# A change to a kernel

A Trainium2 kernel in raw Bass. Each change is traced through the code before it is run; then its result is given, and at the end why.

## The inputs

From the reference program:

~~~python
D_MODEL = 1024
BATCH = 1
SEQ = 256
DEPTH = 1
D_MIX = D_MODEL
D_LRU = D_MIX // 2
D_ATTN = D_MIX - D_LRU
N_LRU_BLOCKS = 8
LRU_BLOCK = D_LRU // N_LRU_BLOCKS
CONV_WIDTH = 4
LRU_C = 8.0
N_HEADS = 8
HEAD_DIM = D_ATTN // N_HEADS
MOBA_BLOCK = 256
MOBA_TOPK = 3
Q_CHUNK = 32
REL_BUCKETS = 32
REL_MAX_DIST = 128
N_GROUPS = 4
EXPERTS_PER_GROUP = 8
N_EXPERTS = N_GROUPS * EXPERTS_PER_GROUP
EXPERT_TOPK = 2
D_EXPERT = 256
MOE_ROWS = 128
LN_EPS = 1e-5
DEEPNORM_ALPHA = (2.0 * DEPTH) ** 0.25
DEEPNORM_BETA = (8.0 * DEPTH) ** -0.25
N_MOD = 6
D_IN_PROJ = 2 * D_LRU + 3 * D_ATTN
DEPTH_2 = 4
N_MIXERS = 3
N_SUB = 3
NORM_EPS = 1e-6
D_FF = 2816
MACARON_W = 0.5
N_A = (DEPTH_2 + 2) // 3
N_B = (DEPTH_2 + 1) // 3
N_C = DEPTH_2 // 3
N_A_VRES = max(N_A - 1, 0)
RW_HEAD = 64
RW_HEADS = D_MODEL // RW_HEAD
RW_DECAY_LORA = max(32, int(round(1.8 * D_MODEL ** 0.5 / 32)) * 32)
RW_AAA_LORA = max(32, int(round(1.8 * D_MODEL ** 0.5 / 32)) * 32)
RW_GN_EPS = 64e-5
MB_GROUPS = 8
def setup_inputs(seed=0):
    out = dict(first_inputs(seed))
    for name, value in second_inputs(seed + 1).items():
        if name != "x":
            out[name + "_2"] = value
    return out
def setup_inputs(seed=0):
    import zlib
    import numpy as np
    out = dict(_drawn_inputs(seed))
    spreads = {}
    factors = {'b_ada': 3.141,
     'conv_b': 7.651,
     'w_gate_a': 2.778,
     'b_gate_a': 8.0,
     'b_gate_x': 8.0,
     'norm_lru_g': 8.0,
     'norm_attn_g': 8.0,
     'b_router_group': 8.0,
     'b_router_expert': 26.595,
     'rw_w1_2': 8.0,
     'rw_w2_2': 8.0,
     'rw_a0_2': 6.151,
     'rw_k_k_2': 3.685,
     'rw_k_a_2': 3.339,
     'rw_ln_w_2': 5.434,
     'rw_ln_b_2': 8.0,
     'rw_v0_2': 64.0,
     'rw_v1_2': 21.52,
     'mb_conv_b_2': 7.457,
     'mb_D_2': 3.614,
     'mb_norm_g_2': 4.056,
     'sw_q_norm_2': 8.0,
     'sw_k_norm_2': 8.0,
     'sw_sinks_2': 64.0,
     'rw_v2_2': 8.0}
    for name, (base, spread) in spreads.items():
        noise = np.random.default_rng([zlib.crc32(name.encode()), seed]).standard_normal(out[name].shape)
        drawn = base * np.exp(spread * noise) if base else spread * noise
        out[name] = jnp.asarray(drawn.astype(out[name].dtype))
    for name, factor in factors.items():
        out[name] = (out[name] * factor).astype(out[name].dtype)
    return out
~~~

## The kernel

This version passes the check below. Parts that the changes do not touch are left out, as marked.

~~~python
from contextlib import ExitStack
import numpy as np
import concourse.bass as bass
from concourse import mybir
P = 128
SEQ = 256
D = 1024
KC = D // P
D_LRU, D_ATTN = 512, 512
HEADS_A, HEAD = 8, 64
REL_BUCKETS, REL_MAX_DIST = 32, 128
N_GROUPS, PER_GROUP = 4, 8
# ... lines 13 to 39 left out
def rows_padded(w):
    out = np.zeros((P, w.shape[1]), w.dtype)
# ... lines 42 to 104 left out
def weight_arrays(inp):
# ... lines 106 to 114 left out
    for key in ("gate_a", "gate_x"):
        w = np.zeros((P, D_LRU // P, P), np.float32)
# ... lines 117 to 169 left out
def column_array(inp):
    place, total = column_plan()
    out = np.zeros((P, total), np.float32)
# ... lines 173 to 203 left out
def const_plan():
    sizes = [("ident", P), ("ones", P), ("heads", P), ("below", HALF), ("above", LEVELS * HALF), ("strict", HALF), ("eye", HALF),
             ("causal", 2 * P), ("zeros", P), ("slide", 2 * RW_HEADS - 2),
# ... lines 207 to 212 left out
def const_array():
    place, total = const_plan()
    out = np.zeros((P, total), np.float32)
# ... lines 216 to 231 left out
    slide = np.zeros((P, 2 * RW_HEADS - 2))
# ... lines 233 to 235 left out
    band = np.zeros((P, 2, SEQ), np.float32)
# ... lines 237 to 246 left out
    hot = np.zeros((REL_BUCKETS + 1, 2 * SEQ), np.float32)
# ... lines 248 to 254 left out
        self.before = 0
# ... lines 256 to 261 left out
class Core:
    def __init__(self, nc, stream, cols_dram, consts_dram, place, fill):
# ... lines 264 to 287 left out
        self.zeros = nc.alloc_sbuf_tensor("zeros_split", [P, 4 * P], mybir.dt.float32r)
# ... lines 289 to 292 left out
        self.psum = nc.alloc_psum_tensor("banks", [P, 8, 512], F32)
# ... lines 294 to 301 left out
    def weight_slots(self, i):
        return [self.bufs_split[:, i, 0:D], self.bufs_split[:, i, D:2 * D], self.w_spare[:]]
    def const(self, name):
        at, n = const_plan()[0][name]
        return self.consts[:, at:at + n]
    def load_const(self, sync, name, dst):
        at, n = const_plan()[0][name]
        s = self.event("constant_loaded")
        sync.dma_start(dst, self.consts_dram[:, at:at + n]).then_inc(s.sem, s.count(16))
        sync.wait_ge(s.sem, s.made)
    def col(self, name):
        at, n = column_plan()[0][name]
        return self.cols[:, at:at + n]
    def event(self, name):
        if name not in self.names:
            self.names[name] = Event(self.nc, name)
        return self.names[name]
    def end_stage(self):
        for s in self.names.values():
            s.before = s.made
    def load_ahead(self, sync, upto_key, upto=0, after=None):
        if upto_key:
            upto = min(len(self.fill), self.place[upto_key][0] + SLOTS)
        for u in range(self.loaded_units, upto):
            if u >= SLOTS:
                sync.wait_ge(self.freed.sem, u - SLOTS + 1)
            n = self.fill[u]
            sync.dma_start(self.ring[:, u % SLOTS, 0:n], self.stream[u, :, 0:n])\
                .then_inc(self.loaded[u % SLOTS].sem, self.loaded[u % SLOTS].count(16))
            if after:
                after(u - SLOTS)
        self.loaded_units = max(self.loaded_units, upto)
    def weights(self, pe, key):
        unit, at, n, _ = self.place[key]
        pe.wait_ge(self.loaded[unit % SLOTS].sem, 16 * (unit // SLOTS + 1))
        return self.ring[:, unit % SLOTS, at:at + n]
    def used(self, pe, key, instruction, done=None):
        last_of_unit = self.place[key][3]
        if done:
            instruction.then_inc(done.sem, done.count(1))
            if last_of_unit:
                pe.wait_ge(done.sem, done.made)
                pe.nop().then_inc(self.freed.sem, self.freed.count(1))
        elif last_of_unit:
            instruction.then_inc(self.freed.sem, self.freed.count(1))
    def project(self, pe, key, rhs, out, done=None, kcs=KC, m=P, arrived=None):
        w = self.weights(pe, key).rearrange("p (k m) -> p k m", k=kcs)
        for k in range(kcs):
            if arrived:
                pe.wait_ge(arrived.sem, arrived.at(k + 1))
            last = pe.matmul(out, w[:, k, :], rhs(k), start=(k == 0), stop=(k == kcs - 1))
        self.used(pe, key, last, done)
def weight_high(core, act, b, key, slots, done):
    high = core.event("w_high")
    unit, at, n, _ = core.place[key]
    act.wait_ge(core.loaded[unit % SLOTS].sem, 16 * (unit // SLOTS + 1))
    if b >= len(slots):
        act.wait_ge(done.sem, done.at(b - len(slots) + 1))
    act.activation(slots[b % len(slots)], core.ring[:, unit % SLOTS, at:at + n], ACT.Copy).then_inc(high.sem, high.count(1))
def weight_low(core, dve, b, key, slots):
    high, low = core.event("w_high"), core.event("w_low")
    unit, at, n, _ = core.place[key]
    dve.wait_ge(high.sem, high.at(b + 1))
    dve.tensor_tensor(core.ring_split[unit % SLOTS][:, at:at + n], core.ring[:, unit % SLOTS, at:at + n],
                      slots[b % len(slots)].bitcast(F32), ALU.subtract).then_inc(low.sem, low.count(1))
def weight_parts(core, b, key, slots, kcs=KC):
    unit, at, n, _ = core.place[key]
    return [w.rearrange("p (k m) -> p k m", k=kcs) for w in (slots[b % len(slots)], core.ring_split[unit % SLOTS][:, at:at + n])]
def three_products(pe, out, w, x, start, stop):
    (w_high, w_low), (x_high, x_low) = w, x
    pe.matmul(out, w_high, x_high, start=start, stop=False, skip_group_check=True)
    pe.matmul(out, w_high, x_low, start=False, stop=False, skip_group_check=True)
    return pe.matmul(out, w_low, x_high, start=False, stop=stop, skip_group_check=True)
def project_split(core, pe, b, key, slots, x, out, done, kcs=KC):
    low = core.event("w_low")
    w = weight_parts(core, b, key, slots, kcs)
    pe.wait_ge(low.sem, low.at(b + 1))
    for k in range(kcs):
        last = three_products(pe, out, [part[:, k, :] for part in w], [part[:, k, :] for part in x], k == 0, k == kcs - 1)
    core.used(pe, key, last, done)
# ... lines 382 to 388 stand in the diff
            pe.wait_ge(arrived.sem, arrived.at(k // per + 1))
        for b in range(2):
            last = three_products(pe, bank[:, b * SEQ:(b + 1) * SEQ], [part[:, k, :] for part in w[b]], [part[:, k, :] for part in x],
                                  False, k == kcs - 1)
            if k == kcs - 1:
                core.used(pe, keys[b], last, done)
def split_low(core, dve, out, rows, high, shift, c, arrived, lowered):
    dve.wait_ge(arrived.sem, arrived.at(c + 1))
    dve.scalar_tensor_tensor(out[:, c, :], rows[:, c, :], shift[:, c:c + 1], high[:, c, :].bitcast(F32), ALU.add, ALU.subtract)\
        .then_inc(lowered.sem, lowered.count(1))
def chain(core, eng, name):
    s = core.event(f"{name}_step")
    def link(instruction):
        instruction.then_inc(s.sem, s.count(1))
        eng.wait_ge(s.sem, s.made)
        return instruction
    return link
def setup_stage(core, x_in):
    with core.nc.Block() as block:
        @block.sync
        def _(sync):
            s = core.event("setup_loaded")
            sync.dma_start(core.consts[:], core.consts_dram[:, 0:const_plan()[0]["band"][0]]).then_inc(s.sem, s.count(16))
            sync.dma_start(core.cols[:], core.cols_dram).then_inc(s.sem, s.count(16))
            sync.dma_start(core.x[:], x_in.rearrange("(c p) t -> p c t", p=P)).then_inc(s.sem, s.count(16))
            sync.wait_ge(s.sem, s.at(48))
    core.end_stage()
def store_stage(core, out):
    with core.nc.Block() as block:
        @block.sync
        def _(sync):
            s = core.event("stored")
            sync.dma_start(out.rearrange("(c p) t -> p c t", p=P), core.x[:]).then_inc(s.sem, s.count(16))
            sync.wait_ge(s.sem, s.at(16))
    core.end_stage()
def ada_quarter(core, dve, q, slot, c_row, into):
    done = core.event("ada_step")
    w = slot[:, q * D:(q + 1) * D]
    dve.tensor_tensor_reduce(w, w, c_row, 1.0, 0.0, ALU.mult, ALU.add, into).then_inc(done.sem, 1)
FIRST_HALVES, SECOND_HALVES = 4, 4
def first_ada_stage(core, cent, squares):
    slots = [core.bufs[:, 4 + 2 * q:6 + 2 * q, :].rearrange("p b n -> p (b n)") for q in range(3)]
    c_row = core.bufs[:, 3, D:2 * D]
    table = core.small[:, 0:HEADS_A]
    rows = [core.bufs[:, q, :] for q in range(2)]
    buckets = core.bufs[:, 2, 0:2 * SEQ]
    bank = lambda h: core.psum[:, 4 + h % 4, :]
    with core.nc.Block() as block:
        summed, mean_spread, centered, squared, square_sums, root_spread = (core.event(n) for n in (
            "x_summed", "x_spread", "centered", "squared", "square_sum", "spread"))
        c_loaded, silu_ready, step = core.event("c_loaded"), core.event("c_silu"), core.event("ada_step")
        loaded = [core.event(f"ada_loaded{q}") for q in range(3)]
        table_ready, buckets_loaded, distances, copied, stored = (
            core.event(n) for n in ("table", "buckets_loaded", "distances", "rows_copied", "rows_stored"))
        @block.sync
        def _(sync):
            sync.dma_start(c_row, core.c_rows[0:1, :].to_broadcast([P, D])).then_inc(c_loaded.sem, c_loaded.count(16))
            at, n = const_plan()[0]["buckets"]
            sync.dma_start(buckets, core.consts_dram[:, at:at + n]).then_inc(buckets_loaded.sem, buckets_loaded.count(16))
            sync.wait_ge(table_ready.sem, table_ready.at(1))
            sync.dma_start(table[0:REL_BUCKETS, :], core.rel_bias).then_inc(table_ready.sem, table_ready.count(16))
            for k in range(FIRST_HALVES):
                if k >= 3:
                    sync.wait_ge(step.sem, step.at(4 * (k - 2)))
                sync.dma_start(slots[k % 3], core.ada[k, :, :]).then_inc(loaded[k % 3].sem, loaded[k % 3].count(16))
            for q in range(2):
                sync.wait_ge(copied.sem, copied.at(4 * q + 4))
                sync.dma_start(core.scratch[:, 4 * q:4 * q + 4, :], rows[q].rearrange("p (h j) -> p h j", h=4))\
                    .then_inc(stored.sem, stored.count(16))
            core.load_ahead(sync, None, SLOTS - 1)
            sync.wait_ge(stored.sem, stored.at(32))
        @block.scalar
        def _(act):
            act.wait_ge(c_loaded.sem, c_loaded.at(16))
            act.activation(c_row, c_row, ACT.Silu).then_inc(silu_ready.sem, silu_ready.count(1))
            act.activation(core.zeros[:].rearrange("p (a t) -> p a t", t=P), core.const("zeros").unsqueeze(1).to_broadcast([P, 4, P]), ACT.Copy)
            center_on_scalar(core, act, cent, squares, centered, squared)
            root_of_tokens(core, act)
            for h in range(HEADS_A):
                act.wait_ge(distances.sem, distances.at(h + 1))
                act.activation(rows[h // 4][:, (h % 4) * 512:(h % 4 + 1) * 512], bank(h), ACT.Copy)\
                    .then_inc(copied.sem, copied.count(1))
        @block.tensor
        def _(pe):
            meaned, inverse = core.event("token_mean"), core.event("inverse")
            token_sums(core, pe, core.x, 0, None, summed)
            pe.wait_ge(meaned.sem, meaned.at(1))
            spread_tokens(core, pe, 0, MEAN_BANK, mean_spread)
            token_sums(core, pe, squares, 0, squared, square_sums, per=2)
            pe.wait_ge(inverse.sem, inverse.at(1))
            spread_tokens(core, pe, 2, ROOT_BANK, root_spread)
            pe.wait_ge(table_ready.sem, table_ready.at(17))
            pe.wait_ge(buckets_loaded.sem, buckets_loaded.at(16))
            for h in range(HEADS_A):
                if h >= 4:
                    pe.wait_ge(copied.sem, copied.at(h - 3))
                pe.matmul(bank(h), table[0:REL_BUCKETS + 1, h:h + 1].to_broadcast([REL_BUCKETS + 1, P]),
                          buckets[0:REL_BUCKETS + 1, :], start=True, stop=True).then_inc(distances.sem, distances.count(1))
        @block.vector
        def _(dve):
            dve.memset(table[0:REL_BUCKETS + 1, :], 1.0).then_inc(table_ready.sem, table_ready.count(1))
            dve.wait_ge(summed.sem, summed.at(1))
            mean_of_tokens(core, dve, 0)
            dve.wait_ge(mean_spread.sem, mean_spread.at(1))
            center_on_vector(core, dve, cent, core.x, centered)
            dve.wait_ge(square_sums.sem, square_sums.at(1))
            inverse_root_of_tokens(core, dve, 0, float(D), LN_EPS)
            dve.wait_ge(silu_ready.sem, silu_ready.at(1))
            for k in range(FIRST_HALVES):
                dve.wait_ge(loaded[k % 3].sem, loaded[k % 3].at(16 * (k // 3 + 1)))
                for q in range(4):
                    ada_quarter(core, dve, q, slots[k % 3], c_row, core.mod_sums[:, 4 * k + q:4 * k + q + 1])
            dve.wait_ge(step.sem, step.at(4 * FIRST_HALVES))
            n = 4 * FIRST_HALVES
            link = chain(core, dve, "dve")
            link(dve.tensor_tensor(core.mod[:, 0:n], core.mod_sums[:, 0:n], core.col("b_ada")[:, 0:n], ALU.add))
            dve.tensor_scalar(core.gain[:], core.mod[:, KC:2 * KC], 1.0, None, ALU.add)
# ... lines 506 to 514 stand in the diff
                             start=(c == first), stop=(c == first + n - 1))
    last.then_inc(summed.sem, summed.count(1))
def spread_tokens(core, pe, column, bank, spread, at=0):
    for t in range(2):
        last = pe.matmul(core.psum[:, bank, at + t * P:at + (t + 1) * P],
                         core.by_token[:, column + t:column + t + 1].to_broadcast([P, P]), core.const("ident"),
                         start=True, stop=True)
    last.then_inc(spread.sem, spread.count(1))
def root_of_tokens(core, act, turn=0, n=2):
    scaled, rooted = core.event("scaled"), core.event("rooted")
    act.wait_ge(scaled.sem, scaled.at(turn + 1))
    act.activation(core.by_token[:, 2:2 + n], core.by_token[:, 2:2 + n], ACT.Sqrt).then_inc(rooted.sem, rooted.count(1))
def inverse_root_of_tokens(core, dve, bank, count, eps, turn=0, n=2):
    scaled, rooted, inverse = core.event("scaled"), core.event("rooted"), core.event("inverse")
    dve.tensor_scalar(core.by_token[:, 2:2 + n], core.psum[:, bank:bank + n, 0], 1.0 / count, eps, ALU.mult, ALU.add)\
        .then_inc(scaled.sem, scaled.count(1))
    dve.wait_ge(rooted.sem, rooted.at(turn + 1))
    dve.reciprocal(core.by_token[:, 2:2 + n], core.by_token[:, 2:2 + n]).then_inc(inverse.sem, inverse.count(1))
def mean_of_tokens(core, dve, bank):
    meaned = core.event("token_mean")
    dve.tensor_scalar(core.by_token[:, 0:2], core.psum[:, bank:bank + 2, 0], -1.0 / D, None, ALU.mult)\
        .then_inc(meaned.sem, meaned.count(1))
class NextNorm:
    def __init__(self, core, kind, squares, bank, eps=NORM_EPS, turn=0):
        self.core, self.kind, self.squares, self.bank, self.eps, self.turn = core, kind, squares, bank, eps, turn
        self.ready, self.squared, self.summed, self.spread = (core.event(n) for n in ("x_ready", "x_squared", "x_summed", "x_spread"))
    def on_tensor(self, pe):
# ... lines 542 to 555 stand in the diff
    def on_scalar(self, act):
        if self.kind == "root":
            for c in range(KC):
                self.square(act, c)
            root_of_tokens(self.core, act, self.turn)
    def on_vector(self, dve):
        dve.wait_ge(self.summed.sem, self.summed.at(1))
        if self.kind == "mean":
            mean_of_tokens(self.core, dve, self.bank)
        else:
            inverse_root_of_tokens(self.core, dve, self.bank, float(D), self.eps, self.turn)
def apply_root(core, dve, out, rows, gain, c):
    applied = core.event("norm_applied")
    dve.scalar_tensor_tensor(out[:, c, :], rows[:, c, :], gain[:, c:c + 1], core.psum[:, ROOT_BANK, 0:SEQ], ALU.mult, ALU.mult)\
        .then_inc(applied.sem, applied.count(1))
def apply_shift(core, act, out, rows, shift, c, shifted):
    applied = core.event("norm_applied")
    act.wait_ge(applied.sem, applied.at(c + 1))
    act.activation(out[:, c, :], rows[:, c, :], ACT.Identity, bias=shift[:, c:c + 1]).then_inc(shifted.sem, shifted.count(1))
def center_on_vector(core, dve, cent, src, centered):
    mean = core.psum[:, MEAN_BANK, 0:SEQ].unsqueeze(1).to_broadcast([P, 2, SEQ])
    for c in range(0, KC, 2):
        dve.tensor_tensor(cent[:, c:c + 2, :], src[:, c:c + 2, :], mean, ALU.add).then_inc(centered.sem, centered.count(1))
def center_on_scalar(core, act, cent, squares, centered, squared):
    for c in range(0, KC, 2):
        act.wait_ge(centered.sem, centered.at(c // 2 + 1))
        act.activation(squares[:, c:c + 2, :], cent[:, c:c + 2, :], ACT.Square).then_inc(squared.sem, squared.count(1))
def center_stage(core, cent, squares, gain, shift, dst, pre=None, then=None):
    with core.nc.Block() as block:
        centered, squared, summed, spread, shifted = (
            core.event(n) for n in ("centered", "squared", "square_sum", "spread", "x_ready"))
        after = NextNorm(core, then, squares, 6, turn=1) if then else None
        @block.tensor
        def _(pe):
            inverse = core.event("inverse")
            token_sums(core, pe, squares, 4, squared, summed, per=2)
            pe.wait_ge(inverse.sem, inverse.at(1))
            spread_tokens(core, pe, 2, ROOT_BANK, spread)
            if after:
                after.on_tensor(pe)
        @block.scalar
        def _(act):
            center_on_scalar(core, act, cent, squares, centered, squared)
            root_of_tokens(core, act)
            for c in range(KC):
                apply_shift(core, act, dst, cent, shift, c, shifted)
                if c and then == "root":
                    after.square(act, c - 1)
            if then == "root":
                after.square(act, KC - 1)
                root_of_tokens(core, act, turn=1)
        @block.vector
        def _(dve):
            link = chain(core, dve, "dve")
            center_on_vector(core, dve, cent, core.x, centered)
            if pre:
                pre(dve, link)
            dve.wait_ge(summed.sem, summed.at(1))
            inverse_root_of_tokens(core, dve, 4, float(D), LN_EPS)
            dve.wait_ge(spread.sem, spread.at(1))
            for c in range(KC):
                apply_root(core, dve, cent, cent, gain, c)
            if after:
                after.on_vector(dve)
    core.end_stage()
def pair_norm_stage(core, rows, squares, gains):
    n = KC // 2
    with core.nc.Block() as block:
        squared, summed, spread = (core.event(x) for x in ("squared", "square_sum", "spread"))
        @block.tensor
        def _(pe):
            inverse = core.event("inverse")
            token_sums(core, pe, squares, 4, squared, summed, n=n)
            token_sums(core, pe, squares, 6, squared, summed, n=n, first=n)
            pe.wait_ge(inverse.sem, inverse.at(1))
            for q in range(2):
                spread_tokens(core, pe, 2 + 2 * q, ROOT_BANK, spread, at=q * SEQ)
        @block.scalar
        def _(act):
            for c in range(KC):
                act.activation(squares[:, c, :], rows[:, c, :], ACT.Square).then_inc(squared.sem, squared.count(1))
            root_of_tokens(core, act, n=4)
        @block.vector
        def _(dve):
            dve.wait_ge(summed.sem, summed.at(2))
# ... lines 641 to 646 left out
def glu_stage(core, key, n, src, residual, gates=None, ada=None, shift=None, early=0, pre=None, then=None, next_key=None):
# ... lines 648 to 655 left out
    after = NextNorm(core, then, core.buf(6), 0) if then else None
    next_early = 2 if next_key else 0
    with nc.Block() as block:
# ... lines 659 to 677 left out
        def in_turns(eng, unit, turn_end=None):
            for first, last, with_ada in ((0, ada_turns, True), (ada_turns, turns, False)):
                if first < last:
                    with eng.Fori(first, last) as turn:
# ... lines 682 to 699 left out
        def _(pe):
            def three(out, w, x, start, stop):
                pe.matmul(out, w(0), x(0), start=start, stop=False, skip_group_check=True)
                pe.matmul(out, w(0), x(1), start=False, stop=False, skip_group_check=True)
                return pe.matmul(out, w(1), x(0), start=False, stop=stop, skip_group_check=True)
# ... lines 705 to 714 left out
            def first_up_products():
                pe.matmul(core.psum[:, 0, :], core.zeros[:, 0:P], core.zeros[:], start=True, stop=True)
# ... lines 717 to 744 left out
            for b in range(4):
                pe.matmul(core.psum[:, 4 + b, :], core.zeros[:, 0:P], core.zeros[:], start=True, stop=True)
# ... lines 747 to 850 left out
        def _(dve):
            ready = act_done if gates is None else gated
# ... lines 853 to 856 left out
            def product(j, at):
                dve.wait_ge(ready.sem, ready.at(at))
# ... lines 859 to 938 left out
            for c in range(KC):
# ... lines 940 to 942 left out
                if after:
                    added.then_inc(after.ready.sem, after.ready.count(1))
# ... lines 945 to 965 left out
def first_projection_stage(core, rows, shift, raw, xc, y_act, qk, v_tok):
# ... lines 967 to 970 left out
    with core.nc.Block() as block:
        projected, raw_copied, u_high, u_low, convolved, summed = (
# ... lines 973 to 1089 left out
        bank = lambda g: core.psum[:, 2 * g:2 * g + 2, :].rearrange("p b (c t) -> p (b c) t", t=SEQ)
# ... lines 1091 to 1142 left out
def attention_stage(core, heads, q, k, v, bias, out, s_buf, p_buf, pt_buf, sinks=None):
# ... lines 1144 to 1146 left out
    bank = lambda n, h: core.psum[:, 2 * n + h % 2, :].rearrange("p (a t) -> p a t", a=2)
# ... lines 1148 to 1240 left out
def first_output_stage(core, merged, residual, pre, c_row):
    y = core.psum[:, 0:4, :].rearrange("p b (c t) -> p (b c) t", t=SEQ)
    after = NextNorm(core, "mean", None, 4)
    slots = [core.bufs[:, 4 + 2 * q:6 + 2 * q, :].rearrange("p b n -> p (b n)") for q in range(2)]
    first, count = FIRST_HALVES + SECOND_HALVES, 12 - FIRST_HALVES - SECOND_HALVES
    with core.nc.Block() as block:
# ... lines 1247 to 1249 left out
        def _(sync):
            for k in range(count):
                if k >= 2:
                    sync.wait_ge(step.sem, step.at(4 * (k - 1)))
                sync.dma_start(slots[k % 2], core.ada[first + k, :, :]).then_inc(ada_loaded[k % 2].sem, ada_loaded[k % 2].count(16))
# ... lines 1255 to 1261 left out
        def _(dve):
            link = chain(core, dve, "dve")
            pre(dve, link)
            for k in range(count):
                dve.wait_ge(ada_loaded[k % 2].sem, ada_loaded[k % 2].at(16 * (k // 2 + 1)))
                for q in range(4):
                    at = 4 * (first + k) + q
# ... lines 1269 to 1271 left out
            dve.tensor_tensor(core.mod[:, 4 * first:6 * KC], core.mod_sums[:, 4 * first:6 * KC], core.col("b_ada")[:, 4 * first:6 * KC], ALU.add)
            for c in range(KC):
                if c % 2 == 0:
                    dve.wait_ge(projected.sem, projected.at(c + 2))
                residual(dve, y, c).then_inc(after.ready.sem, after.ready.count(1))
            after.on_vector(dve)
    core.end_stage()
def output_stage(core, key, n, rows, high, low, slots, residual, pre, next_key=None):
    y = core.psum[:, 0:4, :].rearrange("p b (c t) -> p (b c) t", t=SEQ)
    after = NextNorm(core, "root", core.buf(9), 4)
# ... lines 1282 to 1285 left out
    with core.nc.Block() as block:
# ... lines 1287 to 1293 left out
        def _(pe):
            project_first_pair(core, pe, keys[0:2], slots, (high, low), core.psum[:, 0, :], u_low, projected, kcs=n, per=2)
# ... lines 1296 to 1312 left out
        def _(dve):
# ... lines 1314 to 1326 left out
            for c in range(KC):
                if c % 2 == 0:
                    dve.wait_ge(projected.sem, projected.at(c + 2))
                residual(dve, y, c).then_inc(after.ready.sem, after.ready.count(1))
# ... lines 1331 to 1442 left out
    rows = lambda x, h: x[HEAD * (h % 2):HEAD * (h % 2) + HEAD, h // 2, :]
# ... lines 1444 to 1462 left out
def head_rms_stage(core, x, n, gains, squares, roots):
    banks = core.psum[:, 0:8, :].rearrange("p b (c t) -> p (b c) t", t=SEQ)
    with core.nc.Block() as block:
        squared, summed, scaled, rooted = (core.event(s) for s in ("squared", "square_sum", "scaled", "rooted"))
        @block.scalar
        def _(act):
            for c in range(n):
                act.activation(squares[:, c, :], x[:, c, :], ACT.Square).then_inc(squared.sem, squared.count(1))
# ... lines 1471 to 1473 left out
        def _(pe):
            for c in range(n):
                pe.wait_ge(squared.sem, squared.at(c + 1))
                last = pe.matmul(banks[:, c, :], core.const("heads"), squares[:, c, :], start=True, stop=True)
            last.then_inc(summed.sem, summed.count(1))
        @block.vector
        def _(dve):
            link = chain(core, dve, "dve")
            dve.wait_ge(summed.sem, summed.at(1))
# ... lines 1483 to 1563 left out
    rows = lambda x, c, h: x[HEAD * (h % 2):HEAD * (h % 2) + HEAD, c, :]
# ... lines 1565 to 1574 left out
def rwkv_projection_stage(core, jobs, h, dx, xs, after=None):
# ... lines 1576 to 1788 left out
def value_mix_stage(core, v, gate, first, v_first):
    with core.nc.Block() as block:
        read = core.event("v_first_read")
        @block.sync
        def _(sync):
            sync.dma_start(first, v_first).then_inc(read.sem, read.count(16))
        @block.vector
        def _(dve):
            link = chain(core, dve, "dve")
            dve.wait_ge(read.sem, read.at(16))
            link(dve.tensor_tensor(first, first, v, ALU.subtract))
            link(dve.tensor_tensor(first, first, gate, ALU.mult))
            link(dve.tensor_tensor(v, v, first, ALU.add))
# ... lines 1802 to 1893 left out
def rwkv_chunk_stage(core, r, k, v, a, b, level_bufs, solve_buf, wide):
# ... lines 1895 to 1903 left out
    scaled = core.state[:, 1, :].rearrange("p (c m) -> p c m", m=HEAD)
    bank = lambda q: core.psum[:, q, :]
    zeros = core.zeros
# ... lines 1907 to 1915 left out
    with core.nc.Block() as block:
# ... lines 1917 to 1921 left out
        wait = lambda eng, name, count: eng.wait_ge(sig[name].sem, sig[name].at(count))
        done = lambda instruction, name: instruction.then_inc(sig[name].sem, sig[name].count(1))
        @block.tensor
        def _(pe):
# ... lines 1926 to 1957 left out
            def products_with_k(n, part):
# ... lines 1959 to 1964 left out
                first = (5, 2)[part]
                for h in range(4 * part, 4 * part + 4):
                    at = (h // 2 - 2 * part) * SEQ
                    last = pe.matmul(bank(first + h % 2)[:, at:at + SEQ], rows(k, n, h), a_and_r(n, h), start=True, stop=True)
# ... lines 1969 to 1975 left out
            def c_products(n):
# ... lines 1977 to 1982 left out
                if ck:
                    for parity in range(2):
                        pe.matmul(bank(4 + parity)[:, 0:4 * HEAD], zeros[:, 0:P], zeros[:, 0:4 * HEAD], start=True, stop=True)
                    for h in range(8):
                        pe.matmul(out(h), rows(a, n, h), scaled[HEAD * (h % 2):HEAD * (h % 2) + HEAD, 4 * g + h // 2, :],
                                  start=False, stop=False, skip_group_check=True)
                for h in range(8):
                    last = pe.matmul(out(h), ak_t[:, h, :], tok[:, 2, h // 2, (h % 2) * HEAD:(h % 2 + 1) * HEAD],
                                     start=not ck, stop=True, skip_group_check=True)
# ... lines 1992 to 2009 left out
            def y_products(n):
# ... lines 2011 to 2015 left out
                if ck:
                    pe.matmul(bank(2), zeros[:, 0:P], zeros[:], start=True, stop=True)
                    for h in range(8):
                        pe.matmul(out(h), scaled[half(h), 4 * g + h // 2, :], rows(r, n, h), start=False, stop=False,
                                  skip_group_check=True)
                for h in range(8):
                    pe.matmul(out(h), tok[:, 2, h // 2, half(h)], rk_t[:, h, :], start=not ck, stop=False, skip_group_check=True)
                    last = pe.matmul(out(h), u_[:, h, :], rb_t[:, h, :], start=False, stop=True, skip_group_check=True)
# ... lines 2024 to 2156 left out
        def _(dve):
# ... lines 2158 to 2176 left out
            def k_copies(n, part):
                wait(dve, "k_products", 2 * n + part + 1)
                first, heads = (5, 2)[part], slice(4 * part, 4 * part + 4)
                banks = core.psum[:, first:first + 2, :].rearrange("p b (c a t) -> p c b a t", c=2, a=2)
# ... lines 2181 to 2246 left out
def rwkv_norm_stage(core, n, y, cent, tmp, bonus, g, out):
    flat = lambda x: x.rearrange("p c t -> p (c t)")
    sums = lambda q: core.psum[:, 4 * q:4 * q + 4, :].rearrange("p b t -> p (b t)")
    with core.nc.Block() as block:
        mean, centered, squared, summed, scaled, rooted, inverse, spread = (
            core.event(x) for x in ("mean_sum", "centered", "squared", "square_sum", "scaled", "rooted", "inverse", "spread"))
        by_head, head_sums = core.rstd[0:RW_HEADS, :], core.psum[0:RW_HEADS, 4, 0:SEQ]
        @block.tensor
        def _(pe):
# ... lines 2256 to 2258 left out
            pe.wait_ge(squared.sem, squared.at(1))
            sum_heads(core, pe, head_sums, tmp).then_inc(summed.sem, summed.count(1))
# ... lines 2261 to 2263 left out
        def _(act):
            act.wait_ge(centered.sem, centered.at(1))
            act.activation(flat(tmp), flat(cent), ACT.Square).then_inc(squared.sem, squared.count(1))
# ... lines 2267 to 2269 left out
        def _(dve):
# ... lines 2271 to 2274 left out
            dve.wait_ge(summed.sem, summed.at(1))
# ... lines 2276 to 2415 left out
    rows = lambda q: work[0:H, q * SEQ:(q + 1) * SEQ]
# ... lines 2417 to 2478 left out
        rows = core.psum[:, 1:3, :].rearrange("p b (h a t) -> p (b h) a t", h=2, a=2)
# ... lines 2480 to 2572 left out
def group_rms_stage(core, y, squares, roots):
    sums = core.psum[:, 0:4, :].rearrange("p b (g t) -> p (b g) t", t=SEQ)
    with core.nc.Block() as block:
        squared, summed, scaled, rooted = (core.event(s) for s in ("squared", "square_sum", "scaled", "rooted"))
        @block.scalar
        def _(act):
            for g in range(MB_GROUPS):
                act.activation(squares[:, 2 * g:2 * g + 2, :], y[:, 2 * g:2 * g + 2, :], ACT.Square)\
                    .then_inc(squared.sem, squared.count(1))
# ... lines 2582 to 2584 left out
        def _(pe):
            for g in range(MB_GROUPS):
                pe.wait_ge(squared.sem, squared.at(g + 1))
                for c in range(2):
                    last = pe.matmul(sums[:, g, :], core.const("ones"), squares[:, 2 * g + c, :], start=(c == 0), stop=(c == 1))
            last.then_inc(summed.sem, summed.count(1))
        @block.vector
        def _(dve):
            link = chain(core, dve, "dve")
            dve.wait_ge(summed.sem, summed.at(1))
# ... lines 2595 to 2622 left out
def layer_ffn(core, i, s, early, next_key=None):
# ... lines 2624 to 2636 left out
    layer_ffn(core, i, 0, early=2 if i else 0)
    (rwkv, mamba, window_attention)[i % 3](core, i)
    layer_ffn(core, i, 1, early=0 if i % 3 == 1 else 3, next_key=f"ffn{i + 1}0" if i + 1 < DEPTH_2 else None)
def build(nc, place, fill, parts, stream, ada, c_rows, cols, consts, rel_bias, x_in, out):
    core = Core(nc, stream, cols, consts, place, fill)
    core.rel_bias, core.ada = rel_bias, ada
    core.c_rows = c_rows
    core.gates = nc.dram_tensor("gate_rows", (N_EXPERTS, SEQ), F32, kind="Internal").ap()
    core.scratch = nc.dram_tensor("bias_rows", (P, HEADS_A, 2 * SEQ), F32, kind="Internal").ap()
    core.v_first = nc.dram_tensor("v_first", (P, KC, SEQ), F32, kind="Internal").ap()
    setup_stage(core, x_in)
    if "first" in parts:
# ... lines 2649 to 2653 left out
PARTS = ("first", "L0", "L1", "L2", "L3")
def kernel(**inputs):
# ... lines 2656 to 2659 left out
    stream = np.zeros((len(fill), P, UNIT), np.float32)
    weights = weight_arrays(inp)
    for key, (unit, at, n, _) in place.items():
# ... lines 2663 to 2679 left out
~~~

## The check

Each version is built for the chip and then run in the instruction-level simulator with its race detector on. The run must end, and the outputs must be finite and agree with the reference within bounds. A version can fail by a data race, a semaphore race, a deadlock, NaN or inf, wrong values, a read of memory that it has not written, or a refusal by the build. The simulator fills memory that was never written with NaN and refuses most reads of bytes that still belong to an earlier tile. The race detector takes semaphore waits and drains, with what follows from them, as order. Queue order serves between TensorE's matmuls and transposes, except in the row-tile case below; on another engine it does not order a compute instruction's write after an earlier compute instruction's read, whatever the distance. It also counts as data races, when nothing orders them, two engines on one PSUM bank and 32-partition quadrant, reads included; two matmuls from different row tiles of one tiling mode into one bank and quadrant; and two Pool instructions in which different Q7 cores both read or both write the same 16 partitions, the cores being counted from each operand's start partition. A wait on an engine's compute instruction covers its earlier compute instructions. Most reads of SBUF or PSUM bytes last written under another tensor's name are refused, padding included.

## Change 1, to the kernel above

~~~diff
--- before.py
+++ after.py
@@ -382,7 +382,8 @@
 def project_first_pair(core, pe, keys, slots, x, bank, arrived, done, kcs=KC, per=1):
     low = core.event("w_low")
     w = [weight_parts(core, b, key, slots, kcs) for b, key in enumerate(keys)]
-    pe.matmul(bank, core.zeros[:, 0:P], core.zeros[:], start=True, stop=True)
+    for _ in range(10):
+        pe.matmul(bank, core.zeros[:, 0:P], core.zeros[:], start=True, stop=True)
     pe.wait_ge(low.sem, low.at(2))
     for k in range(kcs):
         if k % per == 0:
@@ -506,9 +507,13 @@
             step.made += 4 * FIRST_HALVES
     core.end_stage()
 MEAN_BANK, ROOT_BANK = 2, 3
-def token_sums(core, pe, rows, bank, arrived, summed, n=KC, per=1, first=0):
+def zero_products(core, pe, bank, n):
+    for _ in range(n):
+        pe.matmul(core.psum[:, bank, SEQ:2 * SEQ], core.zeros[:, 0:P], core.zeros[:, 0:SEQ], start=False, stop=True, skip_group_check=True)
+def token_sums(core, pe, rows, bank, arrived, summed, n=KC, per=1, first=0, filled=0):
     for c in range(first, first + n):
         if arrived and c % per == 0:
+            zero_products(core, pe, (bank + 2) % 8, filled)
             pe.wait_ge(arrived.sem, arrived.at(c // per + 1))
         for t in range(2):
             last = pe.matmul(core.psum[:, bank + t, 0:1], rows[:, c, t * P:(t + 1) * P], core.const("ones")[:, 0:1],
@@ -542,14 +547,16 @@
         core = self.core
         if self.kind == "mean":
             meaned = core.event("token_mean")
-            token_sums(core, pe, core.x, self.bank, self.ready, self.summed)
+            token_sums(core, pe, core.x, self.bank, self.ready, self.summed, filled=1)
             pe.wait_ge(meaned.sem, meaned.at(1))
             spread_tokens(core, pe, 0, MEAN_BANK, self.spread)
         else:
             inverse = core.event("inverse")
-            token_sums(core, pe, self.squares, self.bank, self.squared, self.summed)
+            token_sums(core, pe, self.squares, self.bank, self.squared, self.summed, filled=1)
+            zero_products(core, pe, (self.bank + 2) % 8, 6)
             pe.wait_ge(inverse.sem, inverse.at(self.turn + 1))
             spread_tokens(core, pe, 2, ROOT_BANK, self.spread)
+            zero_products(core, pe, (self.bank + 2) % 8, 4)
     def square(self, act, c):
         act.wait_ge(self.ready.sem, self.ready.at(c + 1))
         act.activation(self.squares[:, c, :], self.core.x[:, c, :], ACT.Square).then_inc(self.squared.sem, self.squared.count(1))
~~~

### Trace

1. Inventory.
- Hunk 1, `project_first_pair`: the zero matmul into `bank` is issued ten times, each `start=True`. Its callers include `output_stage`, with bank 0.
- Hunk 2: new `zero_products` writes `core.psum[:, bank, SEQ:2 * SEQ]` from `core.zeros`, `start=False`. `token_sums` gets `filled=0` and calls it on bank `(bank + 2) % 8` before each arrival wait.
- Hunk 3: `NextNorm.on_tensor` passes `filled=1`. The root kind also issues 6 products before the `inverse` wait and 4 after `spread_tokens`.
- No semaphore, shape or SBUF allocation changes.

2. Do ten openings in hunk 1 change the sums? Each computes zeros.T @ zeros over 512 columns with `start=True`, clears the bank's bits, writes 0.0 and sets all 512 column bits. The tenth leaves what the single one left. The data products follow with start `False`, so they add onto 0.0. All ten precede `pe.wait_ge(low.sem, low.at(2))`, as the single one did, and nothing of this stage is in the bank yet. They are full-array matmuls on one queue, and the PSUM page of the Trainium skill says PSUM writes land in issue order. The sums are unchanged.

3. Are the new operands legal? `core.zeros` is `[P, 4 * P]` float32r. The stationary slice is 128 columns, the moving slice 256, and the output is 256 fp32 columns, 1 KiB inside one 2 KiB bank. The 128-partition, 256-column form already stands in `c_products` as `zeros[:, 0:4 * HEAD]`. The bytes are written by the scalar activation in `first_ada_stage`, which has no increment of its own. No printed `NextNorm` is built in that stage, which calls `token_sums` directly with `filled=0`. The first printed consumer in the "first" part lies in a later Block, as do the zero matmuls already there, so it rests on the same ordering as they do.

4. Which bank does each printed `NextNorm` fill?
- `center_stage`: bank 6, so (6+2)%8 = 0.
- `glu_stage`: bank 0, so 2.
- `first_output_stage`: bank 4, so 6.
- `output_stage`: bank 4, so 6.
The token sums take banks 6 and 7; 0 and 1; 4 and 5; 4 and 5. `inverse_root_of_tokens` reads `core.psum[:, bank:bank + n, 0]` with n=2, the same pairs. None includes the filled bank, so the DVE read of the sums meets no fill in its bank.

5. Run `token_sums` for the mean kind in `first_output_stage`. At c=0 one fill of bank 6 goes out, then the wait for ready 1, then two one-column matmuls into banks 4 and 5. At c=4 the same happens with ready 5; at c=7 with ready 8. Meanwhile DVE's `residual` reads y in banks 0 to 3. Bank 6 is apart from both. The fill at c=0 has no new wait, so it can overlap DVE's `pre` and the ada reductions. The printed reductions touch SBUF only. The body of `pre` is left out, so no access by it to bank 6 can be shown.

6. `glu_stage`: bank 2 is `MEAN_BANK`. Can a fill damage the mean spread? For the mean kind all eight fills, c=0 to 7, are issued before `pe.wait_ge(meaned.sem, ...)`; `spread_tokens` then writes columns 0 to 255 of bank 2 with `start=True`. The fills are columns 256 to 511 and go first in the queue. The spread lands whole, and `center_on_vector` reads only `0:SEQ` in a later stage. The mean branch has no trailing fill. For the root kind the spread goes to bank 3, while the six and the four go to bank 2.

7. Is somebody still reading bank 2 in `glu_stage` when the fill for c=0 goes out? That fill precedes the wait for ready or squared. Zeroing of banks 4 to 7 is printed for the down products. The up products use low banks, whose readers are ACT and DVE; `product` has `dve.wait_ge(ready.sem, ready.at(at))`. PE's wait for the last product before the last down product, and the place of `on_tensor`, are in omitted lines. Token sums already write banks 0 and 1 after that same point, though only after the ready wait. If the down products consume every DVE product, PE has waited past all reads of the up banks. The printed lines show no conflict, though this is the least covered place.

8. `center_stage`, root kind, turn 1: PE first waits `arrived` four times, then `pe.wait_ge(inverse.sem, inverse.at(1))`, spreads, then enters `on_tensor`, where the fills touch bank 0. DVE's `pre` stands before `inverse_root_of_tokens`, and a wait on a compute instruction covers earlier compute instructions of its engine; thus even a bank 0 read in `pre` is ordered. `apply_root` then reads bank 3 and the new sums take 6 and 7. Bank 0 has no printed reader here. The mean read in bank 2 also precedes the inverse.

9. Do the set bits spoil a later accumulation? A fill with `start=False` adds 0.0 or overwrites with zero, and leaves bits set in columns 256 to 511. Later printed users open their bank first: `first_up_products` covers bank 0 with `start=True`; `project_first_pair` does so too; `token_sums` has `start=(c == first)`; `spread_tokens` and `products_with_k` use `start=True`. In `y_products` and `c_products` with `ck`, a zero matmul with `start=True` comes first, and without it every group starts itself. A start clears the bank's bits on the 32-partition quadrants its output touches, so the stale ones vanish there. Within the filled stage no accumulating group is printed in the filled bank.

10. Could adding onto unwritten PSUM bring NaN? Bank 6 was fully written in `first_ada_stage` by the distance matmuls, `bank(h)` for h=2 and 6. In bank 0 and bank 2 a preceding start clears the bits, making the fill an overwrite, or the columns hold earlier products. In any case no printed reader takes columns 256 to 511 before a fresh write.

11. The four trailing fills carry no increment, and `spread` fires before them. Does the next stage's ACT or DVE access to bank 0, 2 or 6 race them? They are last in their Block for `center_stage`. The Block end likely orders engine completions. No count moves, since no fill increments; every wait keeps its value and the PE queue cannot block on the added matmuls.

12. Weighing: the riskiest access is the unawaited first fill of bank 2 in `glu_stage`, then that of bank 6 beside `pre`. For the first, the likely cover is the down products' wait on DVE, which sits behind `dve.wait_ge(ready.sem, ready.at(at))`. For the trailing fills it is the Block end. Values, semaphores and operands come out unchanged. The forecast is that the version passes, with a small remaining chance of a PSUM bank conflict in omitted lines.

Verdict before the run: it passes the check (chance of passing: 87 in 100).

### Result

The version passed the check. It also gave the right result on a Trainium2 chip.

## Why change 1 passed

A near version failed with a data race:

~~~text
PsumBankConflict: PSUM bank conflict (core 0): DVE READ(banks) and the earlier PE WRITE(banks) both use PSUM bank 6, partitions 0-31, and nothing orders them: the earlier instruction is PE instruction #5485 and engine DVE is only synchronized with PE instructions through #5479.
Prior Instruction I-5239 :  PE Matmult out=[dt.float32@banks_set+3328:[[4096, 128], [1, 256]]] in=[dt.float32r@zeros_split_set:[[512, 128], [1, 256]], dt.float32r@zeros_split_set:[[512, 128], [1, 128]]] start_tensor_calc=False stop_tensor_calc=True tile_size=(128, 128) tile_position=(0, 0) 
[cut]
~~~

From that version to this one:

~~~diff
--- before.py
+++ after.py
@@ -514,5 +514,5 @@
     for c in range(first, first + n):
         if arrived and c % per == 0:
-            zero_products(core, pe, bank, filled)
+            zero_products(core, pe, (bank + 2) % 8, filled)
             pe.wait_ge(arrived.sem, arrived.at(c // per + 1))
         for t in range(2):
@@ -554,8 +554,8 @@
             inverse = core.event("inverse")
             token_sums(core, pe, self.squares, self.bank, self.squared, self.summed, filled=1)
-            zero_products(core, pe, self.bank, 6)
+            zero_products(core, pe, (self.bank + 2) % 8, 6)
             pe.wait_ge(inverse.sem, inverse.at(self.turn + 1))
             spread_tokens(core, pe, 2, ROOT_BANK, self.spread)
-            zero_products(core, pe, self.bank, 4)
+            zero_products(core, pe, (self.bank + 2) % 8, 4)
     def square(self, act, c):
         act.wait_ge(self.ready.sem, self.ready.at(c + 1))
~~~

The weak place is the root branch of `on_tensor`. `last.then_inc(summed.sem, summed.count(1))` ends `token_sums`, and the six extra products follow it without an increment. DVE, released by `dve.wait_ge(self.summed.sem, self.summed.at(1))`, then reads `core.psum[:, bank:bank + n, 0]` with no order against those six. What keeps this right is the bank: `zero_products(core, pe, (self.bank + 2) % 8, 6)`. In `center_stage` the sums use banks 6 and 7 and the fills bank 0. In the other printed uses the pairs are 0 and 1 against 2, and 4 and 5 against 6.

The near version had `zero_products(core, pe, self.bank, 6)`. Its message shows it: DVE is synchronized through #5479, likely the last sum matmul, and #5485 is six later. Offset 3328 is 6 * 512 + 256, so bank 6, columns from 256. That fits `NextNorm(core, then, squares, 6, turn=1)`. Separate columns do not help. The message counts the whole bank, and the PSUM page of the Trainium skill says the hardware collides by bank and 32-partition quadrant, disjoint columns included.

The fills inside the `token_sums` loop precede the `summed` increment, so that wait covers them in either version.

The trace in hindsight. The forecast was right. Step 4 decided it: it set each sum pair against its fill bank and found them disjoint. It did not say that the six fills come after the `summed` increment, which is what makes the disjoint banks necessary; step 12 ranked other places as riskier. Step 7 rested on left-out lines of `glu_stage`, step 5 on the unseen body of `pre`, and step 11 inferred that a Block's end orders engines. The pass settles these doubts for the simulator's check. The correct chip run is consistent with them.

To carry over. When filler matmuls are added after the increment that releases a PSUM reader, compare their bank, not their columns, with every bank that reader can still be reading.
